# A change to a kernel

A Trainium2 kernel in raw Bass. Each change is traced through the code before it is run; then its result is given, and at the end why.

## The inputs

From the reference program:

~~~python
D_MODEL = 1024
BATCH = 1
SEQ = 256
DEPTH = 1
ATTN_HEADS = 8
ATTN_KV_HEADS = 2
ATTN_HEAD_DIM = 128
IDX_HEADS = 4
IDX_HEAD_DIM = 64
TOPK_MAX = 256
Q_BLOCK = 128
ROPE_THETA = 500000.0
ROPE_FRACTION = 4
SSD_EXPAND = 2
SSD_D_INNER = SSD_EXPAND * D_MODEL
SSD_HEAD_DIM = 64
SSD_HEADS = SSD_D_INNER // SSD_HEAD_DIM
SSD_GROUPS = 4
SSD_STATE = 128
SSD_CONV = 4
SSD_CHUNK = 128
SSD_CONV_CH = SSD_D_INNER + 2 * SSD_GROUPS * SSD_STATE
MEM_LEN = 256
MEM_HEADS = 4
MEM_HEAD_DIM = D_MODEL // MEM_HEADS
PEER_HEADS = 8
PEER_N_KEYS = 128
PEER_N_EXPERTS = PEER_N_KEYS * PEER_N_KEYS
PEER_KEY_DIM = 128
PEER_TOPK = 16
PEER_TOKEN_BLOCK = 128
N_BRANCHES = 2
EPS = 1e-6
IN_SPLIT_SIZES = (
    ATTN_HEADS * ATTN_HEAD_DIM,
    ATTN_KV_HEADS * ATTN_HEAD_DIM,
    ATTN_KV_HEADS * ATTN_HEAD_DIM,
    IDX_HEADS * IDX_HEAD_DIM,
    IDX_HEAD_DIM,
    IDX_HEADS,
    SSD_D_INNER,
    SSD_CONV_CH,
    SSD_HEADS,
    N_BRANCHES * D_MODEL,
)
GRID_W = 64
CTX_LEN = 256
def setup_inputs(seed=0):
    out = dict(first_inputs(seed))
    for name, value in second_inputs(seed + 1).items():
        if name != "x":
            out[name + "_2"] = value
    return out
def setup_inputs(seed=0):
    import zlib
    import numpy as np
    out = dict(_drawn_inputs(seed))
    spreads = {}
    factors = {'d_skip': 4.212,
     'ssd_norm_g': 3.249,
     'norm_cross_g': 7.531,
     'norm_mem_g': 6.914,
     'norm_ffn_g': 21.568,
     'norm_final_g': 7.733,
     'ctx_2': 47.303,
     'c_ctx_2': 30.348,
     'hg_norm_2': 11.442,
     'sgu_norm_g_2': 9.429,
     'sgu_norm_b_2': 50.197,
     'b_spatial_2': 10.561,
     'conv_b_2': 35.52,
     'norm_ffn_2': 5.251}
    for name, (base, spread) in spreads.items():
        noise = np.random.default_rng([zlib.crc32(name.encode()), seed]).standard_normal(out[name].shape)
        drawn = base * np.exp(spread * noise) if base else spread * noise
        out[name] = __import__('jax').numpy.asarray(drawn.astype(out[name].dtype))
    for name, factor in factors.items():
        out[name] = (out[name] * factor).astype(out[name].dtype)
    return out
~~~

## The kernel

This version passes the check below. Parts that the changes do not touch are left out, as marked.

~~~python
from contextlib import ExitStack
import numpy as np
import concourse.bass as bass
from concourse import mybir
P = 128
T = 256
TT = T // P
D = 1024
KC = D // P
EPS = 1e-6
TWO_PI = [6.28125, float(np.float32(2 * np.pi - 6.28125) // 2**-20 * 2**-20), 0.0]
TWO_PI[2] = float(2 * np.pi - TWO_PI[0] - TWO_PI[1])
# ... lines 13 to 46 left out
RING = 4
# ... lines 48 to 50 left out
def stream_tile(sec, i):
    if sec == "units":
        return FIRST["experts"] + (0 if i == 0 else 2 * i - 1)
    if sec == "values":
        return FIRST["experts"] + (2 * P - 1 if i == P - 1 else 2 * i + 2)
    if sec == "in_xbc":
# ... lines 57 to 68 stand in the diff
    (SPLIT, "in2", 0, 1), (PLAIN, "ada1", 8, 16), (PLAIN, "ada2", 0, 4), (SPLIT, "in2", 1, 28),
    (PLAIN, "ada2", 4, 16), (PLAIN, "out2", 0, 8),
]
RING_TILES = [(kind, sec, i) for kind, sec, a, b in RING_PLAN for i in range(a, b)]
N_RING = len(RING_TILES)
IN_RING = {(sec, i): g for g, (kind, sec, i) in enumerate(RING_TILES)}
SPLIT_IN_RING = [g for g, (kind, sec, i) in enumerate(RING_TILES) if kind == SPLIT]
E0 = {}
for _e, _g in enumerate(SPLIT_IN_RING):
    E0.setdefault(RING_TILES[_g][1], _e)
SPLIT_AT = {g: e for e, g in enumerate(SPLIT_IN_RING)}
PLAIN_COUNT = {}
# ... lines 81 to 86 stand in the diff
U_EARLY, U_EXP, U_GATED = 52, 48, 64
U_LATE = P - U_EARLY - U_GATED
assert U0 % 2 == V0 % 2 == I0 % 2 == F0 % 2 == 0
assert IN_RING["units", 0] % RING == 0 and IN_RING["values", 0] % RING == 0
CONST = {}
_c = 0
for _name, _w in [("ident", P), ("upto", P), ("ones", P), ("after", P), ("before", P), ("causal", P),
# ... lines 94 to 113 left out
N_ROWS = _c
# ... lines 115 to 125 left out
        self.next = 0
    def job(self, *name, bank=None):
        b = self.next if bank is None else bank
        self.next = (b + 1) % 8
        self.fills[b] += 1
        self.at[name] = (b, self.fills[b])
    def loop(self, name, turns, width, banks=None):
# ... lines 133 to 138 left out
def plan_banks():
    B = Banks()
    B.start = {}
# ... lines 142 to 164 left out
    for n in range(24):
# ... lines 166 to 181 left out
            B.job("cb", 1)
        if n in (16, 20):
            for t in range(TT):
                B.job("xsTr", t, (n - 16) // 4)
    groups = [(c, g) for c in range(TT) for g in range(SG)]
    for k in range(len(groups) + 1):
        if k < len(groups):
            B.job("row", *groups[k], 0)
            B.job("row", *groups[k], 1)
        if k == 0:
            for t in range(TT):
                for h in range(2):
                    B.job("mT", t, h)
# ... lines 195 to 204 stand in the diff
            B.job("st" if c == 0 else "yo", g)
    for n in range(8):
        B.job("mk", n)
    for t in range(TT):
        for q in range(4):
            B.job("yTr", t, q)
# ... lines 211 to 214 left out
        B.job("ma", n)
        B.job("ms", n)
# ... lines 217 to 231 stand in the diff
    for t in range(TT):
        for h in range(2):
# ... lines 234 to 244 left out
    for t in range(TT):
        B.job("cp", 1, t, bank=4 + t)
# ... lines 247 to 335 left out
    def by(self, ins, n=1):
# ... lines 337 to 344 left out
def build(nc, A):
    B = plan_banks()
    with ExitStack() as ctx:
# ... lines 348 to 359 left out
        ring = sb("weight_ring", [P, RING, 1024])
        w_hi = sb("weight_high", [P, 2, 1024], F32R)
        w_lo = sb("weight_rest", [P, 2, 1024], F32R)
# ... lines 363 to 368 left out
        rows = sb("rows", [P, N_ROWS])
        stat = sb("stat", [P, 4, 10, TT])
        slots = sb("expert_slots", [P, 4, T])
        x1_hi = over("x1_high", "arena", 30208, [P, KC, T])
        x1_lo = over("x1_rest", "act_feature_major", 0, [P, KC, T])
# ... lines 374 to 387 left out
        a3_hi = over("a3_high", "residual", 0, [P, KC, T])
        a3_lo = over("a3_rest", "act_feature_major", 0, [P, KC, T])
# ... lines 390 to 394 left out
        mods = sb("modulation", [P, 48, 2])
# ... lines 396 to 401 left out
        ring_loaded = [sem(f"ring_loaded{s}") for s in range(RING)]
# ... lines 403 to 413 left out
        names = """norm_sq norm_ms norm_root xn_ready act_ready rope_ready xbc_ready attn_masked attn_exp
            attn_prob dt_abs dt_l adt_ready acs_ready acs_exp seg_exp m_ready adtb_ready xdtd_ready
            y_ready mem_v merged_ready cl_ready cprob gate_sc gate_exp idx_ready onehot_ready
            p_ready silu_c ctx_abs ctx_l ctx_nk ctx_f ctx_k ctx_kd rope_arg rope_sin g_abs g_l g_nk g_logf
            g_k g_kd g_H z_made z_pool dve_columns ctx_e o_ms o_root v_ms v_root rows_used v_ready
            oc_ready gdiag x3_ready ffn_center ffn_gelu x4_ready out_ready act_step dve_step zeros_ready
            neg_a m_hi_ready m_lo_ready at_hi_ready at_lo_ready y_hi_ready y_lo_ready mg_hi_ready
# ... lines 421 to 427 stand in the diff
            return const[:, o:o + w]
        def col(name):
            o, w = COLS[name]
            return cols[:, o:o + w]
        def row(name):
            o, w = ROWS[name]
            return rows[:, o:o + w]
        def area(off, *dims):
            n = int(np.prod(dims))
            assert off + n <= 32768, (off, dims)
            v = arena[:, off:off + n]
            if len(dims) == 1:
                return v
            names_ = "abcd"[:len(dims)]
            return v.rearrange(f"p ({' '.join(names_)}) -> p {' '.join(names_)}",
                               **{k: d for k, d in zip(names_[1:], dims[1:])})
        def raw(e):
            if e < F0:
                g = SPLIT_IN_RING[e]
                return ring[:, g % RING, :], ring_loaded[g % RING], 16 * (g // RING + 1)
# ... lines 448 to 456 stand in the diff
            b, n = B.at[name]
            if turn is not None:
                nc.tensor.wait_ge(bank_free[b], turn * B.per[name] + (n - 1))
            elif n > 1:
                nc.tensor.wait_ge(bank_free[b], n - 1)
            return ps[:, b, :]
        def filled(ins, name):
            ins.then_inc(bank_full[B.at[name][0]], 1)
        def arrived(eng, name, turn=None):
            b, n = B.at[name]
            eng.wait_ge(bank_full[b], n if turn is None else turn * B.per[name] + n)
            return ps[:, b, :]
        def freed(eng, name, turn=None):
            b, n = B.at[name]
            eng.wait_ge(bank_free[b], n if turn is None else turn * B.per[name] + n)
# ... lines 472 to 502 left out
        MV = area(20480, TT, D)
        MG = area(26624, KC, T)
# ... lines 505 to 510 stand in the diff
        SK2 = area(8192, 16, P)
        CAND = area(10240, PH, 256)
# ... lines 513 to 532 left out
        PJ = area(6144, TT, 3584)
# ... lines 534 to 558 left out
        c2s = sb("silu_of_conditions", [P, KC, 2])
# ... lines 560 to 587 left out
        hsl = lambda h: slice(h * P, (h + 1) * P)
        block = ctx.enter_context(nc.Block())
        @block.sync
        def _(sp):
            stream = A["stream"]
            for t in range(TT):
                sp.dma_start(hres[:, t, :], A["x"][0, t * P:(t + 1) * P, :]).then_inc(in_x, 16)
            sp.dma_start(const[:, :], A["const"]).then_inc(in_const, 16)
            sp.dma_start(cols[:, :], A["cols"]).then_inc(in_const, 16)
            sp.dma_start(rows[:, :], A["rows"].partition_broadcast(P)).then_inc(in_const, 16)
            sp.dma_start(small[:, 616:618].bitcast(I32), A["pos"]).then_inc(in_const, 16)
            def fetch(g):
                kind, sec, i = RING_TILES[g]
                sp.dma_start(ring[:, g % RING, :], stream[stream_tile(sec, i)]).then_inc(ring_loaded[g % RING], 16)
            def released(g):
# ... lines 603 to 608 stand in the diff
                    arrived(sp, ("cp", i // 4, 1))
                elif sec == "out2":
                    arrived(sp, ("w2", i // 4, 1))
                else:
                    arrived(sp, ("ad" + sec[3:], "rows", i // 4))
            def store_units(a):
                if a < U_EARLY:
                    freed(sp, ("u1", a % 4), a // 4)
                elif a < U_EARLY + U_GATED:
                    freed(sp, ("u2", a % 4), (a - U_EARLY) // 4)
                else:
                    freed(sp, ("u3", a % 4), (a - U_EARLY - U_GATED) // 4)
                sp.dma_start(spill[a], UNITS[:, a % 4, :]).then_inc(h_out[a % 4], 16)
            def load_units(a):
                sp.wait_ge(h_out[a % 4], 16 * (a // 4 + 1))
                if a >= 4:
                    sp.wait_ge(S["p_ready"], a - 3)
                sp.dma_start(UNITS_IN[:, a % 4, :], spill[a]).then_inc(h_in[a % 4], 16)
            for g in range(N_RING):
# ... lines 628 to 630 left out
                kind, sec, i = RING_TILES[g]
# ... lines 632 to 640 left out
            sp.wait_ge(S["rows_used"], 1)
            for s in range(FRING):
                sp.dma_start(FR[:, s, :], stream[FFN0 + s]).then_inc(ffn_loaded[s], 16)
            with sp.Fori(1, N_FFN // FRING) as i:
                for s in range(FRING):
                    sp.wait_ge(S["hi_used"], i * FRING + (F0 + s - FRING + 2))
                    sp.dma_start(FR[:, s, :], stream[i * FRING + (FFN0 + s)]).then_inc(ffn_loaded[s], 16)
            for t in range(TT):
                sp.wait_ge(S["out_ready"], t + 1)
                sp.dma_start(A["out"][0, t * P:(t + 1) * P, :], XN[:, t, :]).then_inc(out_done, 16)
            sp.wait_ge(out_done, 16 * TT)
        @block.gpsimd
        def _(pool):
            def split_rest(e, turn=None, n=8):
                i_ = 0 if turn is None else turn
                pool.wait_ge(S["hi_ready"], i_ * n + (e + 1))
                if e > 1:
                    pool.wait_ge(S["hi_begun"], i_ * n + e)
                nc.gpsimd.tensor_tensor(w_lo[:, e % 2, :], raw(e)[0], w_hi[:, e % 2, :],
                                        ALU.subtract).then_inc(S["rest_ready"], 1)
# ... lines 661 to 665 left out
            def adt_rows(k):
                c, g = k // SG, k % SG
                if k > 1:
                    arrived(pool, ("row", (k - 2) // SG, (k - 2) % SG, 1))
                nc.gpsimd.tensor_copy(ADTB[:, k % 2], bc(ADT[:, c, 8 * g:8 * g + 8], 2, P)).then_inc(S["adtb_ready"], 1)
            for n in range(12):
                split_rest(E0["in_xbc"] + n)
# ... lines 673 to 675 left out
            for n in range(12, 18):
                split_rest(E0["in_xbc"] + n)
            pool.wait_ge(S["adt_ready"], 1)
            adt_rows(0)
            for n in range(18, 24):
                split_rest(E0["in_xbc"] + n)
            adt_rows(1)
# ... lines 683 to 689 stand in the diff
                pool.dma_start(CX[:, t, :], A["ctx"][0, t * P:(t + 1) * P, :]).then_inc(in_ctx, 16)
            for e in range(E0["cross_q"], E0["cross_out"] + 1):
                split_rest(e)
            arrived(pool, ("co", MH - 1))
            pool.dma_start(KEYS, A["keys"]).then_inc(in_keys, 16)
            for e in range(E0["cross_out"] + 1, U0):
                split_rest(e)
            with pool.Fori(0, U_EARLY // 4) as i:
                for j in range(4):
                    split_rest(U0 + j, i, 4)
# ... lines 700 to 720 left out
            def split_down(r, turn=None):
                e = F0 + r
                n = 0 if turn is None else turn * 6
                pool.wait_ge(S["hi_ready"], n + (e + 1))
                pool.wait_ge(S["hi_begun"], n + e)
                nc.gpsimd.tensor_tensor(w_lo[:, e % 2, :], raw(e)[0], w_hi[:, e % 2, :],
                                        ALU.subtract).then_inc(S["ffn_down_lo_ready"], 1)
            def hidden_rest(value_job, c, par, turn=None):
                pool.wait_ge(S["hidden_made"], c + 1)
                freed(pool, value_job, turn)
                nc.gpsimd.tensor_tensor(hidden_lo[:, par, :], HF, hidden_hi[:, par, :],
                                        ALU.subtract).then_inc(S["hidden_ready"], 1)
# ... lines 733 to 741 left out
        def _(pe):
            def mm(out, lhsT, rhs, start=True, stop=True):
                return nc.tensor.matmul(out, lhsT, rhs, start=start, stop=stop, skip_group_check=True)
            def plain(sec, i):
                g = IN_RING[sec, i]
                pe.wait_ge(ring_loaded[g % RING], 16 * (g // RING + 1))
# ... lines 748 to 771 left out
            def split_tile(e, turn, n, high, rest, rest_ready, rest_count):
                more = 0 if turn is None else turn * n
                pe.wait_ge(S["hi_ready"], more + (e + 1))
                begun, done = high(w_hi[:, e % 2, :])
                begun.then_inc(S["hi_begun"], 1)
                done.then_inc(S["hi_used"], 1)
                pe.wait_ge(rest_ready, rest_count)
# ... lines 779 to 799 left out
            def split_channels(e, job, hi, lo_, turn, n, rest_ready, rest_count, part=0, parts=1):
                b = claim(job, turn) if part == 0 else bank(job)
                at = KC * part
                def high(w):
                    for k in range(KC):
                        ins = mm(b[:, 0:T], w[:, hsl(k)], hi[:, at + k, :], start=(part == k == 0), stop=False)
                        if k == 0:
                            begun = ins
                        ins = mm(b[:, 0:T], w[:, hsl(k)], lo_[:, at + k, :], start=False, stop=False)
                    return begun, ins
                def rest(w):
                    for k in range(KC):
                        ins = mm(b[:, 0:T], w[:, hsl(k)], hi[:, at + k, :], start=False,
                                 stop=(part == parts - 1 and k == KC - 1))
                    return ins
                ins = split_tile(e, turn, n, high, rest, rest_ready, rest_count)
                if part == parts - 1:
                    filled(ins, job)
            def both_ready(name, count):
                pe.wait_ge(S[name + "_hi_ready"], count)
                pe.wait_ge(S[name + "_lo_ready"], count)
# ... lines 821 to 828 left out
            for t in range(TT):
                for h in range(2):
                    transposes(("qTr", t, h), [TOK[:, t, hsl(4 * h + k)] for k in range(4)])
# ... lines 832 to 836 left out
            for t in range(TT):
                for r in range(2):
                    b = claim(("idx", t, r))
                    rs = slice(r * IDH, (r + 1) * IDH)
                    for c in range(2):
                        ins = mm(b[:, c * T:(c + 1) * T], IQT[rs, c, tsl(t)], IKT[rs, :])
                    filled(ins, ("idx", t, r))
# ... lines 844 to 850 stand in the diff
                    b = claim(("lg", t, p))
                    for c in range(2):
                        h = 2 * p + c
                        ins = mm(b[:, c * T:c * T + w], QT[:, h, tsl(t)], KT[:, h // 4, 0:w])
                    filled(ins, ("lg", t, p))
            pe.wait_ge(S["adt_ready"], 1)
            b = claim(("acs",))
            for c in range(TT):
                mm(b[:, c * 32:(c + 1) * 32], C("upto"), ADT[:, c, :])
            for c in range(TT):
                ins = mm(b[:, 64 + c * 32:64 + (c + 1) * 32], C("ones"), ADT[:, c, :])
            filled(ins, ("acs",))
# ... lines 863 to 903 left out
            def modulation_rows(q, j, parts=range(4)):
                b = claim((f"ad{q}", "rows", j)) if parts[0] == 0 else bank((f"ad{q}", "rows", j))
                for m in parts:
                    w = plain(f"ada{q}", 4 * j + m)
                    for k in range(2):
                        ins = mm(b[0:2, :], c2s[:, 2 * m + k, :], w[:, k * 512:(k + 1) * 512],
                                 start=(m == 0 and k == 0), stop=(m == 3 and k == 1))
                    if m < 3:
                        ins.then_inc(S["plain_used"], 1)
                if parts[-1] == 3:
                    filled(ins, (f"ad{q}", "rows", j))
            def modulation_turned(q, j):
                freed(pe, (f"ad{q}", "rows", j))
                row2 = ADA_EARLY[j % 2] if q == 0 else ADA[:, j, :]
                b = claim((f"ad{q}", "turned", j))
# ... lines 919 to 924 stand in the diff
                if k < len(groups):
                    c, g = groups[k]
                    pe.wait_ge(S["adtb_ready"], k + 1)
                    for half in range(2):
                        b = claim(("row", c, g, half))
                        for j in range(4):
                            ins = mm(b[:, hsl(j)], ADTB[:, k % 2, 4 * half + j, :], C("upto"))
                        filled(ins, ("row", c, g, half))
                if k == 0:
# ... lines 934 to 943 stand in the diff
                        pe.wait_ge(S["xdtd_ready"], g + 1)
                    if k == 1:
                        freed(pe, ("BTr",))
                    pe.wait_ge(S["m_ready"], k)
                    b = claim(("yd", c, g))
# ... lines 949 to 952 left out
                    filled(ins, ("yd", c, g))
                    if c == 0:
                        b = claim(("st", g))
                        filled(mm(b, BTOK[:, g, :], XDTD[:, g * 512:(g + 1) * 512]), ("st", g))
                    else:
                        freed(pe, ("st", g))
                        b = claim(("yo", g))
                        filled(mm(b, XBC[:, 20 + g, P:T], STATE[:, g, :]), ("yo", g))
            both_ready("m", 4)
            for n in range(8):
                e = E0["mem_k"] + n
                split_channels(e, ("mk", n), m_hi, m_lo, None, 0, *rest_count(e))
            for t in range(TT):
                pe.wait_ge(S["xn_ready"], 2 * TT + t + 1)
                for q in range(4):
                    transposes(("yTr", t, q), [YT_[:, t, hsl(4 * q + k)] for k in range(4)])
            for b in range(2):
                split_block(E0["mem_v"] + 4 * b, "mv", b, m_hi, m_lo)
            both_ready("at", 2)
            for n in range(8):
                e = E0["merge"] + 3 * n
                split_channels(e, ("ma", n), at_hi, at_lo, None, 0, *rest_count(e))
                if n == 0:
                    both_ready("y", 8)
                for part in range(2):
                    split_channels(e + 1 + part, ("ms", n), y_hi, y_lo, None, 0, *rest_count(e + 1 + part), part, 2)
# ... lines 979 to 989 stand in the diff
                split_channels(e, ("cq", n), a2_hi, a2_lo, None, 0, *rest_count(e))
# ... lines 991 to 996 stand in the diff
                    for c in range(2):
                        h = 2 * p + c
# ... lines 999 to 1001 left out
                    filled(ins, ("cl", t, p))
# ... lines 1003 to 1022 left out
            for b in range(2):
                split_block(E0["cross_out"] + 4 * b, "cw", b, co_hi, co_lo)
# ... lines 1025 to 1028 left out
            for t in range(TT):
                for h in range(2):
                    b = claim(("y", t, h))
                    ins = mm(b, ident, hres[:, t, h * 512:(h + 1) * 512], start=True, stop=False)
            ins.then_inc(S["y_seeded"], 1)
            norm_transposes("a3T", XN, 5)
            token_block("ctx", 2, "cp", CXT)
            both_ready("a3", 4)
# ... lines 1037 to 1043 stand in the diff
            for t in range(TT):
                for q in range(4):
                    b = claim(("sk", t, q))
                    for j in range(4):
                        ins = mm(b[:, hsl(j)], QPT[:, 4 * q + j, tsl(t)], KEYS[:, 4 * q + j, :])
                    filled(ins, ("sk", t, q))
            pe.wait_ge(S["ctx_f"], 1)
            for d in range(2):
                tri = C("after") if d == 0 else C("before")
                for t in range(TT):
                    b = claim(("ce", d, t))
                    far = (t == 0) if d == 0 else (t == 1)
                    ins = mm(b, tri, CLF[:, t, d * 512:(d + 1) * 512], start=True, stop=not far)
                    if far:
                        ins = mm(b, C("ones"), CLF[:, 1 - t, d * 512:(d + 1) * 512], start=False, stop=True)
                    filled(ins, ("ce", d, t))
            def units(a, job, turn):
                e = U0 + a
                ready, count = rest_count(e)
# ... lines 1063 to 1110 left out
            def values(a, turn=None, last=False):
                i_ = 0 if turn is None else turn
                e = V0 + a
                pe.wait_ge(S["p_ready"], i_ * 4 + (a + 1))
                ready, count = rest_count(e)
# ... lines 1116 to 1216 left out
            def down(r, c, par, turn=None, last=False):
                n = 0 if turn is None else turn * 2
                pe.wait_ge(S["hidden_ready"], n + (c + 1))
# ... lines 1220 to 1239 left out
        def _(act):
# ... lines 1241 to 1243 left out
            def evacuate(job, out, turn=None, f=ACT.Copy, src=None, **kw):
                b = arrived(act, job, turn)
                free(func(out, b if src is None else src(b), f, **kw), job)
# ... lines 1247 to 1268 left out
            def split_high(e, turn=None, n=8, rests=None):
                i_ = 0 if turn is None else turn
                src, loaded, count = raw(e)
                per = 16 * n // RING if e < F0 else 16
                act.wait_ge(loaded, i_ * per + count)
                if e > 1:
                    act.wait_ge(S["hi_used"], i_ * n + (e - 1))
# ... lines 1276 to 1280 left out
                func(w_hi[:, e % 2, :], src, ACT.Copy).then_inc(S["hi_ready"], 1)
# ... lines 1282 to 1284 left out
            def high_quarter(n, hi, src, done, ready, per=2):
# ... lines 1286 to 1288 left out
                func(hi[q], src[q], ACT.Copy).then_inc(S[ready], 1)
# ... lines 1290 to 1297 left out
            high_quarters("xT", x1_hi, lambda n: freed(act, ("xT", n // 2, n % 2)), "x1_hi_ready")
            def evacuate_tok(b):
                for t in range(TT):
                    evacuate(("tok", b, t), TOK[:, t, b * 512:(b + 1) * 512])
# ... lines 1302 to 1308 left out
            def evacuate_z(b):
                for t in range(TT):
                    evacuate(("z", b, t), ZT[:, t, b * 512:(b + 1) * 512], f=ACT.Silu)
            def modulation_rows(q, j):
                evacuate((f"ad{q}", "rows", j), ADA_EARLY[j % 2] if q == 0 else ADA[:, j, :], src=lambda b: b[0:2, :])
# ... lines 1314 to 1319 stand in the diff
                if (e - z0) % 4 == 1:
                    evacuate_z((e - z0) // 4 - 1)
            func(c2s[:, :, :].rearrange("p k c -> p (k c)"), col("c2"), ACT.Silu).then_inc(S["silu_c"], 1)
            for t in range(TT):
                for h in range(2):
                    evacuate(("qTr", t, h), QT[:, 4 * h:4 * h + 4, tsl(t)], src=quarters)
            evacuate(("kTr",), KT.rearrange("p k t -> p (k t)"))
            evacuate(("iqTr",), IQT.rearrange("p k t -> p (k t)"))
            evacuate(("ikTr",), IKT, src=lambda b: b[:, 0:T])
            act.wait_ge(S["dt_abs"], 1)
            func(NEGA, row("a_log"), ACT.Exp).then_inc(S["neg_a"], 1)
            step(func(DTS, DTS, ACT.Exp, scale=-1.0))
            func(DTL, DTS, ACT.Ln, bias=1.0).then_inc(S["dt_l"], 1)
            for t in range(TT):
                for r in range(2):
                    evacuate(("idx", t, r), RELU[:, 2 * t + r], f=ACT.Relu, scale=IDH ** -0.5, src=halves)
# ... lines 1336 to 1365 left out
            for n in range(24):
# ... lines 1367 to 1379 left out
                if n == 9:
                    evacuate(("BTr",), BTOK.rearrange("p g n -> p (g n)"))
# ... lines 1382 to 1384 left out
            for k in range(TT * SG):
                for half in range(2):
                    freed(act, ("row", k // SG, k % SG, half))
                func(EM[:, k % 2], EM[:, k % 2], ACT.Exp).then_inc(S["seg_exp"], 1)
                if k == 0:
# ... lines 1390 to 1400 stand in the diff
                if t == 1:
                    act.wait_ge(S["norm_sq"], 5)
                func(EM[:, :, :, :].rearrange("p u h l -> p (u h l)"), YT_[:, t, :], ACT.Square,
                     accum_out=stat[:, 0, 2, t:t + 1]).then_inc(S["norm_sq"], 1)
            for n in range(8):
                split_high(E0["mem_k"] + n + 2)
                evacuate(("mk", n), MKT[:, n, :], src=lambda b: b[:, 0:T])
# ... lines 1408 to 1411 left out
            for m in range(2, 10):
                split_high(E0["mem_v"] + m)
# ... lines 1414 to 1417 left out
                if m % 4 == 1:
                    for t in range(TT):
                        evacuate(("mv", m // 4 - 1, t), MV[:, t, (m // 4 - 1) * 512:(m // 4) * 512])
# ... lines 1421 to 1423 left out
            for m in range(2, 26):
                split_high(E0["merge"] + m)
                if m % 3 == 2 and m > 2:
                    merged_high(m // 3 - 1)
            merged_high(7)
# ... lines 1429 to 1439 stand in the diff
                    split_high(E0["cross_q"] + n + 2)
                evacuate(("cq", n), CQT[:, n, :], src=lambda b: b[:, 0:T])
                if n == 0:
                    act.wait_ge(in_ctx, 16 * TT)
                if n < TT:
# ... lines 1445 to 1450 stand in the diff
                for p in range(2):
                    b = arrived(act, ("cl", t, p))
# ... lines 1453 to 1457 left out
            def evacuate_ctx(b):
                for t in range(TT):
                    evacuate(("cp", b, t), CPJ[:, t, b * 512:(b + 1) * 512])
            evacuate_ctx(0)
            for t in range(TT):
                for m in range(TT):
                    evacuate(("cP", t, m), CPT[:, m, :, tsl(t)], src=quarters)
# ... lines 1465 to 1520 left out
            act.wait_ge(S["slots_negated"], 1)
# ... lines 1522 to 1645 left out
        def _(dve):
            V = nc.vector
            step = Chain(dve, S["dve_step"])
            ts, tt, stt, cp = V.tensor_scalar, V.tensor_tensor, V.scalar_tensor_tensor, V.tensor_copy
            def signal(ins, name, wait=None):
                ins.then_inc(S[name], 1)
                if wait is not None:
                    dve.wait_ge(S[name], wait)
# ... lines 1654 to 1663 left out
            def features(name, out, gain, shift=None, chunks=2):
                for t in range(TT):
                    for h in range(chunks):
# ... lines 1667 to 1669 left out
                        if shift is not None:
                            freed(dve, (name, t, h))
                            signal(tt(o, o, bc(shift[:, 4 * h:4 * h + 4], 2, P), ALU.add), "act_ready")
# ... lines 1673 to 1675 left out
            def rest_quarters(hi, lo_, hi_ready, ready, src=None, per=2):
                for n in range(2 * per):
                    t, h = n // per, n % per
                    dve.wait_ge(S[hi_ready], n + 1)
# ... lines 1680 to 1685 stand in the diff
            step(tt(F, bc(posf, 2, 24), bc(C("freq"), 1, TT), ALU.mult))
            ang = ROPET[:, 0, 0:48]
            for s, (q, shift) in enumerate(((0.0, 0.0), (0.25, float(np.pi / 2)))):
                k = ROPET[:, 1 + s, 0:48]
                r = ROPET[:, 4, 48 * s:48 * s + 48]
                step(ts(k, ang, float(1 / (2 * np.pi)), q, ALU.mult, ALU.add))
                step(ts(k, k, 12582912.0, None, ALU.add))
                step(ts(k, k, -12582912.0, None, ALU.add))
                step(stt(r, k, -TWO_PI[0], ang, ALU.mult, ALU.add))
                step(stt(r, k, -TWO_PI[1], r, ALU.mult, ALU.add))
                step(stt(r, k, -TWO_PI[2], r, ALU.mult, ALU.add))
                step(ts(r, r, shift, float(np.float32(3.1415925)), ALU.add, ALU.min))
                ins = ts(r, r, float(np.float32(-3.1415925)), None, ALU.max)
# ... lines 1699 to 1851 left out
            for g in range(SG):
                freed(dve, ("yd", 1, g))
            for t in range(TT):
                signal(tt(YT_[:, t, :], YT_[:, t, :], ZT[:, t, :], ALU.mult), "y_ready")
            scale_rows(2, SD, lambda t: YT_[:, t, :], lambda t: YT_[:, t, :])
            features("yTr", YT, col("g_ssd"), chunks=4)
            for kv in range(KVH):
                dve.wait_ge(S["at_hi_ready"], kv + 1)
                half = slice(4 * kv, 4 * kv + 4)
                tt(at_lo[:, half, :], AT[kv], at_hi[:, half, :], ALU.subtract).then_inc(S["at_lo_ready"], 1)
            rest_quarters(y_hi, y_lo, "y_hi_ready", "y_lo_ready", YT, 4)
            def merged_rest(n):
                dve.wait_ge(S["mg_hi_ready"], n + 1)
# ... lines 1865 to 1873 stand in the diff
                signal(tt(MG[:, n, :], MG[:, n, :], part, ALU.add), "merged_ready")
# ... lines 1875 to 1880 stand in the diff
                        h = hres[:, t, b * 512:(b + 1) * 512]
                        free(tt(h, h, arrived(dve, (name, b, t)), ALU.add), (name, b, t))
# ... lines 1883 to 1889 left out
            freed(dve, ("ad0", "turned", 3))
            step(tt(mods[:, 0:16, :], mods[:, 0:16, :], bc(col("b_ada")[:, 0:16], 2, 2), ALU.add))
            stt(modsb[:, 0:8], mods[:, 8:16, 0], 1.0, col("g_mix2"), ALU.add, ALU.mult)
            stt(modsb[:, 8:16], mods[:, 8:16, 1], 1.0, col("g_mix2"), ALU.add, ALU.mult)
            cp(modsb[:, 40:48], mods[:, 0:8, 0])
            step(cp(modsb[:, 48:56], mods[:, 0:8, 1]))
# ... lines 1896 to 1980 left out
            signal(tt(CKK, CKK, CEX, ALU.mult), "ctx_kd")
# ... lines 1982 to 1986 left out
            gates(0)
            gates(1)
# ... lines 1989 to 1999 stand in the diff
                    b, n = B.at[("w", (u - 2) % 4)]
                    dve.wait_ge(bank_full[b], i * 2 + (n if u >= 2 else n - 2))
                    for v in range(4):
                        slot = bass.ds(i * 16 + (4 * u + v), 1)
                        ins = ts(ROWHOT[:, u % 2, v, :], C("iota"), slots[:, 0, slot], slots[:, 2, slot],
                                 ALU.is_equal, ALU.mult)
                    ins.then_inc(S["onehot_ready"], 1)
                    if u:
                        quad = bc(slots[:, 1, bass.ds(i * 16 + 4 * u, 4)], 2, P)
                        tt(COLUMN[:, u % 2], bc(C("iota"), 1, 4), quad, ALU.is_equal).then_inc(S["dve_columns"], 1)
            with dve.Fori(0, U_LATE // 4) as i:
                for j in range(4):
                    split_rest(UD + U_GATED + j, "lo_ready", i, 4)
            for u in range(4):
                freed(dve, ("w", u), T // 16 - 1)
            def gate_row(a, turn=None):
                i_ = 0 if turn is None else turn
                row_ = WT[:, a, :] if turn is None else WT[:, turn * 4 + a, :]
                s = a % 4
                dve.wait_ge(h_in[s], i_ * 16 + 16 * (a // 4 + 1))
                if a >= 4:
                    dve.wait_ge(S["hi_begun"], i_ * 4 + (V0 + a - 2))
                tt(GATED[:, s, :], UNITS_IN[:, s, :], row_, ALU.mult).then_inc(S["gated_made"], 1)
                tt(gated_hi[:, s, :], UNITS_IN[:, s, :], row_, ALU.mult).then_inc(S["gated_made"], 1)
                dve.wait_ge(S["gated_made"], i_ * 8 + (2 * a + 2))
                tt(gated_lo[:, s, :], GATED[:, s, :], gated_hi[:, s, :], ALU.subtract).then_inc(S["p_ready"], 1)
# ... lines 2026 to 2075 left out
            gate = PJ[:, :, 0:1024]
# ... lines 2077 to 2109 left out
            for t in range(TT):
# ... lines 2111 to 2113 left out
                for d in range(2):
# ... lines 2115 to 2123 left out
                    signal(ins, "z_made")
                    for lev in range(N_LEVELS):
                        b = arrived(dve, ("gr", t, d, lev)).rearrange("p (h n) -> p h n", h=HH)
                        m = bc(LEV[:, d * 7 + lev, :].bitcast(U32), 1, HH)
# ... lines 2128 to 2133 stand in the diff
                    cp(modsb[:, 24:32], mods[:, 24:32, 0])
                    tt(GBD[:, 0], bc(ident, 1, KC), bc(mods[:, 16:24, 0], 2, P), ALU.mult)
                    signal(tt(GBD[:, 1], bc(ident, 1, KC), bc(mods[:, 40:48, 0], 2, P), ALU.mult), "gdiag")
# ... lines 2137 to 2141 left out
            signal(ts(gst[:, 1, 0], gst[:, 0, 0], 1.0 / P, EPS, ALU.mult, ALU.add), "o_ms")
# ... lines 2143 to 2145 left out
            signal(tt(O, O, bc(R2[:, 0:512], 1, TT), ALU.mult), "rows_used", 1)
            for t in range(TT):
                signal(tt(O[:, t, :], O[:, t, :], PJ[:, t, 2048:2560], ALU.mult), "oc_ready")
# ... lines 2149 to 2165 left out
            tt(x3_lo[:, :, :], actT[:, :, :], x3_hi[:, :, :], ALU.subtract).then_inc(S["x3_lo_ready"], 1)
# ... lines 2167 to 2183 left out
            def hidden_channels(value_job, c, par, turn=None, second=True):
                dve.wait_ge(S["ffn_gelu"], c + 1)
                b = arrived(dve, value_job, turn)[:, 0:T]
                if second:
                    dve.wait_ge(S["hidden_ready"], c)
                tt(HF, GE[:, par, :], b, ALU.mult).then_inc(S["hidden_made"], 1)
# ... lines 2190 to 2252 left out
def kernel(**inputs):
# ... lines 2254 to 2258 left out
    q, k, v, iq, ik, iw, z, xbc, dt, gate = (w_in[:, o[n]:o[n + 1]] for n in range(10))
# ... lines 2260 to 2262 left out
    merge = np.stack([wa, ws0, ws1], axis=1).reshape(24, P, 1024)
# ... lines 2264 to 2272 left out
             token_tiles(kv[:, 1024:]), merge, token_tiles(a["w_out"][0]), feature_tiles(a["w_cross_q"][0]),
# ... lines 2274 to 2311 left out
~~~

## The check

Each version is built for the chip and then run in the instruction-level simulator with its race detector on. The run must end, and the outputs must be finite and agree with the reference within bounds. A version can fail by a data race, a semaphore race, a deadlock, NaN or inf, wrong values, a read of memory that it has not written, or a refusal by the build. The simulator fills memory that was never written with NaN and refuses most reads of bytes that still belong to an earlier tile.

## Change 1, to the kernel above

~~~diff
--- before.py
+++ after.py
@@ -57,12 +57,21 @@
         return FIRST[sec] + X_ORDER[i]
     return FIRST[sec] + i
 X_ORDER = list(range(16, 24)) + list(range(16))
-SPLIT, PLAIN = "split", "plain"
+SPLIT, PLAIN, SUMMED = "split", "plain", "summed"
+def summed_between(sec, a, b, tiles):
+    plan = []
+    for i in range(a, b):
+        plan.append((SPLIT, sec, i, i + 1))
+        if i in tiles:
+            plan.append((SUMMED,) + tiles[i])
+    return plan
 RING_PLAN = [
     (SPLIT, "in_tok", 0, 16), (SPLIT, "in_z", 0, 16), (SPLIT, "in_gate", 0, 16), (SPLIT, "in_xbc", 0, 24),
-    (SPLIT, "mem_k", 0, 1), (PLAIN, "ada0", 0, 16), (SPLIT, "mem_k", 1, 8),
-    (SPLIT, "mem_v", 0, 8), (SPLIT, "merge", 0, 24), (SPLIT, "w_out", 0, 8),
-    (SPLIT, "cross_q", 0, 1), (PLAIN, "ada1", 0, 8), (SPLIT, "cross_q", 1, 8),
+    (SPLIT, "mem_k", 0, 1), (PLAIN, "ada0", 0, 8), (SPLIT, "mem_k", 1, 8),
+    (SPLIT, "mem_v", 0, 8)] + summed_between(
+    "merge", 0, 24, {3 * n + 1: ("ada1", 4 * (n % 2) + n // 2, 4 * (n % 2) + n // 2 + 1) for n in range(8)}) + [
+    (SPLIT, "w_out", 0, 8),
+    (SPLIT, "cross_q", 0, 1), (PLAIN, "ada0", 8, 16), (SPLIT, "cross_q", 1, 8),
     (SPLIT, "cross_out", 0, 1), (PLAIN, "ctx", 0, 4), (SPLIT, "cross_out", 1, 8),
     (SPLIT, "peer_q", 0, 1), (PLAIN, "ctx", 4, 12), (SPLIT, "peer_q", 1, 16),
     (SPLIT, "units", 0, P), (SPLIT, "values", 0, P),
@@ -81,6 +90,10 @@
 for _g, (_kind, _sec, _i) in enumerate(RING_TILES):
     if _kind == PLAIN and _i % 4 < 3:
         PLAIN_COUNT[_g] = len(PLAIN_COUNT) + 1
+SUMMED_COUNT = {}
+for _g, (_kind, _sec, _i) in enumerate(RING_TILES):
+    if _kind == SUMMED:
+        SUMMED_COUNT[_sec, _i] = len(SUMMED_COUNT) + 1
 U0, V0, I0 = E0["units"], E0["values"], E0["in2"]
 F0 = I0 + N_IN2
 UD = U0 + 52
@@ -195,10 +208,10 @@
         if k in (1, 2):
             for t in range(TT):
                 B.job("xsTr", t, k + 1)
-        if k in (2, 4, 6, 8):
-            B.job("ad0", "turned", k // 2 - 1)
-        if k in (0, 2, 4, 6):
-            B.job("ad0", "rows", k // 2)
+        if k in (4, 8):
+            B.job("ad0", "turned", k // 4 - 1)
+        if k in (0, 4):
+            B.job("ad0", "rows", k // 4)
         if k >= 1:
             c, g = groups[k - 1]
             B.job("yd", c, g)
@@ -217,15 +230,16 @@
     for b in range(2):
         for t in range(TT):
             B.job("wo", b, t)
-    B.job("ad1", "rows", 0)
+    B.job("ad0", "rows", 2)
     for t in range(TT):
         for h in range(2):
             B.job("a2T", t, h)
-    B.job("ad1", "rows", 1)
-    for j in range(2):
-        B.job("ad1", "turned", j)
+    B.job("ad0", "rows", 3)
+    for j in range(2, 4):
+        B.job("ad0", "turned", j)
     for n in range(8):
         B.job("cq", n)
+    B.job("ad1", "sums")
     for t in range(TT):
         for p in range(2):
             B.job("cl", t, p)
@@ -421,7 +435,7 @@
             mg_lo_ready a2_hi_ready a2_lo_ready co_hi_ready plain_used y_seeded hi_begun a3_hi_ready
             a3_lo_ready x3_hi_ready x3_lo_ready hi_ready hi_used lo_ready ffn_lo_ready ffn_down_lo_ready
             x1_hi_ready x1_lo_ready x2_hi_ready x2_lo_ready rest_ready column_ready square_made
-            slots_negated gated_made hidden_ready hidden_made""".split()
+            slots_negated gated_made hidden_ready hidden_made summed""".split()
         S = {n: sem(n) for n in names}
         def C(name):
             o, w = CONST[name]
@@ -448,9 +462,14 @@
             r = e - F0
             return FR[:, r % FRING, :], ffn_loaded[r % FRING], 16 * (r // FRING + 1)
         def rest_count(e):
+            early, late = E0["merge"], E0["cross_q"]
+            if e < early:
+                return S["rest_ready"], e + 1
+            if e < late:
+                return S["lo_ready"], e - early + 1
             if e < UD:
-                return S["rest_ready"], e + 1
-            return S["lo_ready"], e - UD + 1
+                return S["rest_ready"], e - (late - early) + 1
+            return S["lo_ready"], e - UD + (late - early) + 1
         def bank(name):
             return ps[:, B.at[name][0], :]
         def claim(name, turn=None):
@@ -505,6 +524,7 @@
         CQT = area(8192, KC, T)
         CL = [area(0, 4, T), area(1024, 4, T)]
         CPT = area(2048, 2, 4, T)
+        ADS1 = area(2048, 2, 512)
         COT = area(10240, KC, T)
         QPT = area(0, 16, T)
         SK = area(4096, TT, 16, P)
@@ -603,6 +623,8 @@
                 kind, sec, i = RING_TILES[g]
                 if kind == SPLIT:
                     sp.wait_ge(*rest_count(SPLIT_AT[g]))
+                elif kind == SUMMED:
+                    sp.wait_ge(S["summed"], SUMMED_COUNT[sec, i])
                 elif i % 4 < 3:
                     sp.wait_ge(S["plain_used"], PLAIN_COUNT[g])
                 elif sec == "ctx":
@@ -683,7 +705,7 @@
             split_rest(E0["mem_k"])
             for k in range(2, TT * SG):
                 adt_rows(k)
-            for e in range(E0["mem_k"] + 1, E0["cross_q"]):
+            for e in range(E0["mem_k"] + 1, E0["merge"]):
                 split_rest(e)
             pool.wait_ge(S["merged_ready"], 8)
             for t in range(TT):
@@ -844,7 +866,7 @@
             with pe.Fori(0, 2) as i:
                 for j in range(8):
                     e = E0["in_gate"] + j
-                    split_channels(e, ("gate", j), x1_hi, x1_lo, i, 8, S["rest_ready"], i * 8 + (e + 1))
+                    split_channels(e, ("gate", j), x1_hi, x1_lo, i, 8, S["rest_ready"], i * 8 + rest_count(e)[1])
             for t in range(TT):
                 w = P * (t + 1)
                 for p in range(4):
@@ -919,6 +941,13 @@
                 for k in range(4):
                     ins = mm(b[:, 2 * k:2 * k + 2], row2[:, hsl(k)], ident[0:2, 0:2])
                 filled(ins, (f"ad{q}", "turned", j))
+            def column_sums(job, last, accs):
+                pe.wait_ge(S["summed"], SUMMED_COUNT[last])
+                b = claim(job)
+                for j, acc in enumerate(accs):
+                    for k in range(4):
+                        ins = mm(b[:, 2 * (4 * j + k):2 * (4 * j + k) + 2], acc[:, hsl(k)], C("ones")[:, 0:2])
+                filled(ins, job)
             pe.wait_ge(S["silu_c"], 1)
             groups = [(c, g) for c in range(TT) for g in range(SG)]
             for k in range(len(groups) + 1):
@@ -934,10 +963,10 @@
                     norm_transposes("mT", MEMX, 1)
                 if k in (1, 2):
                     xs_turned(k + 1)
-                if k in (2, 4, 6, 8):
-                    modulation_turned(0, k // 2 - 1)
+                if k in (4, 8):
+                    modulation_turned(0, k // 4 - 1)
                 if k < len(groups):
-                    modulation_rows(0, k // 2, range(2) if k % 2 == 0 else range(2, 4))
+                    modulation_rows(0, k // 4, (k % 4,))
                 if k >= 1:
                     c, g = groups[k - 1]
                     if c == 0:
@@ -979,11 +1008,11 @@
             both_ready("mg", 8)
             for b in range(2):
                 split_block(E0["w_out"] + 4 * b, "wo", b, mg_hi, mg_lo)
-            modulation_rows(1, 0)
+            modulation_rows(0, 2)
             norm_transposes("a2T", XN, 3)
-            modulation_rows(1, 1)
-            for j in range(2):
-                modulation_turned(1, j)
+            modulation_rows(0, 3)
+            for j in range(2, 4):
+                modulation_turned(0, j)
             both_ready("a2", 4)
             for n in range(8):
                 e = E0["cross_q"] + n
@@ -991,6 +1020,7 @@
             for n in range(8):
                 freed(pe, ("mk", n))
                 freed(pe, ("cq", n))
+            column_sums(("ad1", "sums"), ("ada1", 7), [ADS1[:, j, :] for j in range(2)])
             for t in range(TT):
                 for p in range(2):
                     b = claim(("cl", t, p))
@@ -1037,7 +1067,7 @@
             with pe.Fori(0, 2) as i:
                 for j in range(8):
                     e = E0["peer_q"] + j
-                    split_channels(e, ("pq", j), a3_hi, a3_lo, i, 8, S["rest_ready"], i * 8 + (e + 1))
+                    split_channels(e, ("pq", j), a3_hi, a3_lo, i, 8, S["rest_ready"], i * 8 + rest_count(e)[1])
             for j in range(8):
                 freed(pe, ("pq", j), 1)
             pe.wait_ge(in_keys, 16)
@@ -1314,6 +1344,9 @@
             def modulation_turned(q, j):
                 evacuate((f"ad{q}", "turned", j), mods[:, 16 * q + 4 * j:16 * q + 4 * j + 4, :],
                          src=lambda b: b[:, 0:8].rearrange("p (n c) -> p n c", c=2))
+            def column_sums(job, first, count):
+                evacuate(job, mods[:, first:first + count, :],
+                         src=lambda b: b[:, 0:2 * count].rearrange("p (n c) -> p n c", c=2))
             z0 = E0["in_z"]
             for e in range(z0 + 2, z0 + 18):
                 split_high(e)
@@ -1390,11 +1423,11 @@
                     high_quarters("mT", m_hi, lambda n: freed(act, ("mT", n // 2, n % 2)), "m_hi_ready", MT)
                 if 1 <= k <= SG:
                     evacuate(("st", k - 1), STATE[:, k - 1, :])
-                if k in (2, 4, 6):
-                    modulation_turned(0, k // 2 - 1)
-                if k % 2 == 1:
-                    modulation_rows(0, k // 2)
-            modulation_turned(0, 3)
+                if k == 4:
+                    modulation_turned(0, 0)
+                if k in (3, 7):
+                    modulation_rows(0, k // 4)
+            modulation_turned(0, 1)
             split_high(E0["mem_k"] + 1)
             def ssd_squares(t):
                 act.wait_ge(S["y_ready"], t + 1)
@@ -1429,11 +1462,11 @@
             for m in range(2, 9):
                 split_high(E0["w_out"] + m)
             norm(3, lambda t: hres[:, t, :], lambda t: XN[:, t, :], lambda t: [freed(act, ("wo", b, t)) for b in range(2)])
-            modulation_rows(1, 0)
+            modulation_rows(0, 2)
             high_quarters("a2T", a2_hi, lambda n: freed(act, ("a2T", n // 2, n % 2)), "a2_hi_ready")
-            modulation_rows(1, 1)
-            for j in range(2):
-                modulation_turned(1, j)
+            modulation_rows(0, 3)
+            for j in range(2, 4):
+                modulation_turned(0, j)
             split_high(E0["cross_q"] + 1)
             for n in range(8):
                 if n < 7:
@@ -1445,6 +1478,7 @@
                     func(XN[:, n, :], CX[:, n, :], ACT.Square, accum_out=stat[:, 0, 4, n:n + 1]).then_inc(S["norm_sq"], 1)
                 if n == 3:
                     norm_root(4)
+            column_sums(("ad1", "sums"), 16, 8)
             warm(ACT.Exp)
             for t in range(TT):
                 act.wait_ge(S["cl_ready"], t + 1)
@@ -1680,6 +1714,22 @@
                     q = (slice(None), slice(4 * h, 4 * h + 4), tsl(t))
                     tt(lo_[q], (actT if src is None else src)[q], hi[q], ALU.subtract).then_inc(S[ready], 1)
             rest_quarters(x1_hi, x1_lo, "x1_hi_ready", "x1_lo_ready")
+            def split_rest(e, ready, turn=None, n=8):
+                i_ = 0 if turn is None else turn
+                dve.wait_ge(S["hi_ready"], i_ * n + (e + 1))
+                dve.wait_ge(S["hi_begun"], i_ * n + e)
+                tt(w_lo[:, e % 2, :], raw(e)[0], w_hi[:, e % 2, :], ALU.subtract).then_inc(S[ready], 1)
+            def add_scaled(sec, i, acc):
+                g, n, m = IN_RING[sec, i], SUMMED_COUNT[sec, i], i % 4
+                dve.wait_ge(ring_loaded[g % RING], 16 * (g // RING + 1))
+                if n > 1:
+                    dve.wait_ge(S["summed"], n - 1)
+                w = ring[:, g % RING, :]
+                if m == 0:
+                    step(ts(acc, w[:, 0:512], c2s[:, 0, 0:1], None, ALU.mult))
+                else:
+                    step(stt(acc, w[:, 0:512], c2s[:, 2 * m, 0:1], acc, ALU.mult, ALU.add))
+                signal(stt(acc, w[:, 512:1024], c2s[:, 2 * m + 1, 0:1], acc, ALU.mult, ALU.add), "summed")
             F = ROPET[:, 0, 0:48].rearrange("p (t f) -> p t f", t=TT)
             posf = ROPET[:, 3, 0:2]
             step(cp(posf, small[:, 616:618].bitcast(I32)))
@@ -1865,9 +1915,15 @@
                 tt(mg_lo[:, n, :], MG[:, n, :], mg_hi[:, n, :], ALU.subtract).then_inc(S["mg_lo_ready"], 1)
             for j in range(8):
                 freed(dve, ("gate", j), 1)
+            m0 = E0["merge"]
+            split_rest(m0, "lo_ready")
             for n in range(8):
                 part = area(28672 + T * (n % 2), T)
+                split_rest(m0 + 3 * n + 1, "lo_ready")
+                add_scaled("ada1", 4 * (n % 2) + n // 2, ADS1[:, n % 2, :])
                 free(tt(part, GT[:, n, :], arrived(dve, ("ma", n))[:, 0:T], ALU.mult), ("ma", n))
+                split_rest(m0 + 3 * n + 2, "lo_ready")
+                split_rest(m0 + 3 * n + 3, "lo_ready")
                 free(tt(MG[:, n, :], GT[:, 8 + n, :], arrived(dve, ("ms", n))[:, 0:T], ALU.mult), ("ms", n))
                 freed(dve, ("ma", n))
                 freed(dve, ("ms", n))
@@ -1875,6 +1931,8 @@
                 if n:
                     merged_rest(n - 1)
             merged_rest(7)
+            for e in range(E0["w_out"] + 1, E0["cross_q"]):
+                split_rest(e, "lo_ready")
             def add_residual(name):
                 for b in range(2):
                     for t in range(TT):
@@ -1989,11 +2047,6 @@
             for t in range(TT):
                 freed(dve, ("eTr", t))
             ts(slots[:, 3, :], slots[:, 1, :], -1.0, None, ALU.mult).then_inc(S["slots_negated"], 1)
-            def split_rest(e, ready, turn=None, n=8):
-                i_ = 0 if turn is None else turn
-                dve.wait_ge(S["hi_ready"], i_ * n + (e + 1))
-                dve.wait_ge(S["hi_begun"], i_ * n + e)
-                tt(w_lo[:, e % 2, :], raw(e)[0], w_hi[:, e % 2, :], ALU.subtract).then_inc(S[ready], 1)
             with dve.Fori(0, T // 16) as i:
                 for u in range(4):
                     split_rest(UD + u, "lo_ready", i, 4)
@@ -2128,6 +2181,7 @@
                         free(V.copy_predicated(SM, m, b), ("gr", t, d, lev))
                         freed(dve, ("gr", t, d, lev))
                 if t == TT - 1:
+                    freed(dve, ("ad1", "sums"))
                     freed(dve, ("ad2", "turned", 3))
                     step(tt(mods[:, 16:48, :], mods[:, 16:48, :], bc(col("b_ada")[:, 16:48], 2, 2), ALU.add))
                     stt(modsb[:, 16:24], mods[:, 32:40, 0], 1.0, col("g_ffn2"), ALU.add, ALU.mult)
~~~

### Trace

1. The diff, in order.
   - Ring plan: a SUMMED kind is added. Eight `ada1` tiles move between `merge` tiles. `ada0` is cut into 0..8 (after `mem_k` 0) and 8..16 (after `cross_q` 0).
   - `SUMMED_COUNT` numbers the summed tiles.
   - `plan_banks`: `ad0` rows at k 0 and 4, turned at k 4 and 8. `ad0` rows/turned 2 and 3 replace `ad1`, and an `("ad1", "sums")` job follows `cq`.
   - Semaphore `summed` is added. `rest_count` has four ranges over `rest_ready` and `lo_ready`.
   - `ADS1 = area(2048, 2, 512)` is new.
   - SP: the release of a SUMMED tile waits on `summed`.
   - Pool: its rests stop at `merge` and resume at `cross_q`.
   - PE: `rest_count(e)[1]` in two loops, `column_sums`, and `modulation_rows(0, k // 4, (k % 4,))`.
   - ACT: evacuations follow the new schedule.
   - DVE: `split_rest` moves up, `add_scaled` is added, DVE makes the rests for `merge` and `w_out`, and waits on the sums before `mods` is used.

2. Ring plan. Tile n of the summed set is `4 * (n % 2) + n // 2`: 0, 4, 1, 5, 2, 6, 3, 7, with counts 1..8. So `SUMMED_COUNT["ada1", 7]` is 8. Tiles before `units` number the same (8 + 8 + 8 against 16 + 8), so both modulo-RING asserts still hold.

3. `rest_count`. Pool makes the rests up to `merge`, then from `cross_q`. `merge` plus `w_out` is 24 + 8 = 32 rests. At `e = late` the result is `late - 32 + 1` on `rest_ready`, the next pool increment. At `e = UD` it is 33 on `lo_ready`, after DVE's 32. DVE's run is `m0`, then 3n+1, 3n+2, 3n+3 for n = 0..7, the last being `m0 + 24 = E0["w_out"]`, then `w_out` 1..7: 1 + 24 + 7 = 32. The counts agree.

4. Can merge stall on DVE? At n = 0 the rest of `m0 + 1` needs `hi_begun` of `m0 + 1`, met when PE begins tile `m0`. The first summed tile sits at ring position g0 + 2, whose slot was held by `mem_v` 6. Rests 2 and 3 need tiles 1 and 2 begun, and PE reaches both with rests already issued. The second summed tile reuses the first one's slot after `summed` reaches 1. At n = 7 the same spacing holds. No cycle is found here.

5. `add_scaled` data. For m = 0 the first operation overwrites `acc`; later ones add, and a wait on `summed` at n - 1 orders them. `step` separates the pair inside a tile. Only condition 0 is scaled, and the printed readers of `mods[:, 16:24]` take column 0. `column_sums` contracts partitions with `ones`, so the layout is that of the turned rows. What else lives at arena columns 2048 to 3072 during merge is left out; among printed areas, `CL` ends at 2048 and `CPT` is written after PE has passed the sums.

6. The SSD loop's bank plan. The question: with `rows` now spread over four turns instead of two, does its bank come round again before it is filled? `Banks.job` is `b = self.next if bank is None else bank`, then `self.next = (b + 1) % 8`, with no skipping of a bank in use. The plan for this loop is printed whole, between the kernel and the hunk.
   - k = 0: row, row, four `mT`, then `("ad0", "rows", 0)`. Call its bank r and its fill number n.
   - k = 1: row r+1, row r+2, `xsTr` r+3 and r+4, `yd` r+5, `st` r+6.
   - k = 2: row r+7, then the second row at r+8, which is bank r with fill n + 1.

7. The claim of that second row on PE. At k = 2, `for half in range(2): b = claim(("row", c, g, half))` runs at the head of the turn. `claim` does `nc.tensor.wait_ge(bank_free[b], n - 1)` with the job's own fill number, here n + 1, so it needs `bank_free[r]` at n. That n-th free is the release of `("ad0", "rows", 0)`.

8. Who gives it? ACT's `evacuate((f"ad{q}", "rows", j), ...)` first does `arrived`, a wait for bank_full[r] at n. PE gives that with `if parts[-1] == 3: filled(...)`. Parts is now `(k % 4,)`, so part 3 is issued at k = 3. At k = 0, 1 and 2 only parts 0, 1 and 2 run, with no fill. ACT in turn calls `modulation_rows(0, k // 4)` only for k in (3, 7).

9. So PE at k = 2 waits for a free that needs a fill which PE itself issues at k = 3, later in its own instruction stream. Could another increment of `bank_free[r]` meet the wait? Each fill is released once by its own consumer, and fills before n give at most n - 1. Could the PE queue pass the wait? The Trainium skill's TensorE page says MATMULs stay in program order and only LDWEIGHTS is pulled ahead, so the part-3 matmul cannot get past it.

10. The passing code as a cross-check of the count. There `range(2)` ran at k = 0 and `range(2, 4)` at k = 1, so only four jobs (two rows, two `xsTr`) were claimed between claim and fill. The bank never came round, which explains why the same allocator worked.

11. The second block repeats it. Rows 1 is claimed at k = 4 and filled at k = 7. After it come `yd`, `st` (k = 4), row, row, `yd`, `yo` (k = 5), then row, row at k = 6. The second row at k = 6 is the eighth job after it, again the same bank.

12. Remaining places, briefly. At the cross stage, `rows` 2 and 3 each run all four parts in one call, so no bank is held. The eight jobs before `cq` 0 reach back to rows 2, freed earlier by ACT. Pool's context load now rests on `merged_ready` alone, since the rests that once delayed it have gone; the placement of `CX` is left out. `ADA_EARLY` is left out too. Neither can act before the SSD loop stalls.

13. Weighing. The stall at k = 2 holds on every schedule, since it depends only on PE's program order and the bank plan. It comes before the merge, the sums and the cross stage, so any doubt there is not reached first. With PE stopped, ACT waits on row banks, DVE and pool on their own inputs, and the run never ends. The forecast is a deadlock.

Verdict before the run: it deadlocks (chance of passing: 3 in 100).

### Result

The version deadlocked.

~~~text
DeadlockException: Deadlock detected!
simulate(): machine quiescent with 35 timeline(s) still parked — deadlock:
  core 0 I-10699: parked on SemWait { wait: SyncWait { sync_type: semaphore, id: 107, ant_name: Some("bank_full7"), wait_mode: sem_ge_imm, wait_value: Some(14), wait_reg: None }, receive_overhead_ns: 7 }
  core 0 I-1964: parked on SemWait { wait: SyncWait { sync_type: semaphore, id: 107, ant_name: Some("bank_full7"), wait_mode: sem_ge_imm, wait_value: Some(14), wait_reg: None }, receive_overhead_ns: 35 }
[cut]
~~~

## Trying a fix

Steps 6 to 9 found it; step 11 names its repeat. The two waits for `bank_full7` at 14 fit ACT and SP awaiting the rows job's fill; the message is cut. The repair must claim and fill each rows job within two turns, still with eight early `ada0` tiles.

~~~diff
--- before.py
+++ after.py
@@ -211,5 +211,5 @@
         if k in (4, 8):
             B.job("ad0", "turned", k // 4 - 1)
-        if k in (0, 4):
+        if k in (2, 6):
             B.job("ad0", "rows", k // 4)
         if k >= 1:
@@ -966,6 +966,6 @@
                 if k in (4, 8):
                     modulation_turned(0, k // 4 - 1)
-                if k < len(groups):
-                    modulation_rows(0, k // 4, (k % 4,))
+                if k in (2, 3, 6, 7):
+                    modulation_rows(0, k // 4, range(2 * (k % 2), 2 * (k % 2) + 2))
                 if k >= 1:
                     c, g = groups[k - 1]
~~~

Rows jobs are now claimed at k 2 and 6 and filled at k 3 and 7, with four jobs claimed between; the eighth job after each comes after its fill. ACT's evacuations and the turned jobs keep their turns, and the bank total is unchanged. The stall should go. Hidden risks are the left-out places of `ADA_EARLY`, `CX` and the tenants under `ADS1`, plus fixed banks after the extra sums job. Chance of passing: 66 in 100.

The patched version passed the check.

The run confirms that the stall is gone; it was not repeated on a chip. The patch cures the fault but gives up one part per turn: two parts run at k = 2, 3, 6 and 7. "must claim and fill each rows job within two turns" is too strong, since a bank kept for rows would also do. "ACT and SP" is false: ACT waits for `row`'s free, SP for `plain_used`; Pool, and likely DVE, await the second `row`.

## Why change 1 failed

The rule is in the code: `claim` waits for the bank's previous free, and `filled` comes only with part 3 of a rows job. Nothing but the short span between claim and fill protected these lines before the change.

A chip would hang too (not run): the Trainium skill's TensorE page keeps MATMULs in program order, and its page on hangs names unsatisfiable semaphore waits as a cause.

The trace in hindsight. The forecast was right. Steps 6 to 9 decided it: the eight-job count, the `claim` value and the fill at k = 3 all recount correctly. Step 10's four jobs between claim and fill, and step 11's second occurrence at k = 6, also hold. The patched version claims the rows at k = 2 and 6 and so removes both stalls.

Step 5 left open what else lies in arena columns 2048 to 3072 during merge, and step 12 the placement of `CX` and `ADA_EARLY`; these rest on left-out lines. The deadlock comes before them and settles none of them. Step 5 is too broad on the readers of `mods[:, 16:24]`: the in-place bias add on `mods[:, 16:48, :]` reads both columns. That is harmless, since `column_sums` fills both and the printed use in `GBD` takes column 0. The patched version leaves those places alone and passed the check, which speaks for them in the simulator only.

To carry over. When a change spreads one accumulation over more turns of a loop while banks are dealt round-robin, count the jobs dealt between its claim and its fill. If the count reaches the number of banks, the engine waits for a free that depends on its own later fill.
